# A change to a kernel

A Trainium2 kernel in raw Bass. Each change is traced through the code before it is run; then its result is given, and at the end why.

## The inputs

From the reference program:

~~~python
D_MODEL = 1024
BATCH = 1
SEQ = 256
DEPTH = 2
HEAD_DIM = 64
NSA_HEADS = 8
NSA_KV_HEADS = 2
NSA_GROUP = NSA_HEADS // NSA_KV_HEADS
MOBA_HEADS = 8
MIX_WIDTH = (NSA_HEADS + MOBA_HEADS) * HEAD_DIM
ROT_DIM = HEAD_DIM // 4
ROPE_THETA = 500000.0
CMP_LEN = 32
CMP_STRIDE = 16
CMP_HIDDEN = 256
SLC_BLOCK = 64
SLC_TOPN = 16
WINDOW = 512
MOBA_BLOCK = 256
MOBA_TOPK = 3
Q_BLOCK = 128
SLC_CHUNK = 128
MOBA_CHUNK = 32
D_FF = 2816
EPS = 1e-6
NEG = -1e30
FORCE_BONUS = 1e4
NSA_Q_COLS = NSA_HEADS * HEAD_DIM
NSA_KV_COLS = 3 * 2 * NSA_KV_HEADS * HEAD_DIM
NSA_GATE_COLS = NSA_HEADS * 3
MOBA_COLS = 3 * MOBA_HEADS * HEAD_DIM
IN_COLS = NSA_Q_COLS + NSA_KV_COLS + NSA_GATE_COLS + MOBA_COLS
A_HEADS = 8
IDX_HEADS = 4
IDX_DIM = 64
TOPK_MAX = 256
B_HEADS = 4
B_VDIM = 2 * HEAD_DIM
D_A = A_HEADS * HEAD_DIM
D_B = B_HEADS * B_VDIM
FFN_HIDDEN = -(-8 * D_MODEL // (3 * 256)) * 256
ROPE_THETA_2 = 10000.0
DENSE_Q_BLOCK = 128
SPARSE_Q_BLOCK = 32
POS_OFFSET_MAX = 4096
def setup_inputs(seed=0):
    out = dict(first_inputs(seed))
    for name, value in second_inputs(seed + 1).items():
        if name != "x":
            out[name + "_2"] = value
    return out
def setup_inputs(seed=0):
    import zlib
    import numpy as np
    out = dict(_drawn_inputs(seed))
    spreads = {}
    factors = {'pos_ck': 4.485,
     'norm_ffn2': 2.704,
     'a_q_norm_2': 8.0,
     'a_k_norm_2': 8.0,
     'idx_k_norm_2': 3.909,
     'b_q_norm_2': 6.398,
     'b_k_norm_2': 6.788,
     'b_subln_2': 3.718,
     'ffn_norm_2': 2.725}
    for name, (base, spread) in spreads.items():
        noise = np.random.default_rng([zlib.crc32(name.encode()), seed]).standard_normal(out[name].shape)
        drawn = base * np.exp(spread * noise) if base else spread * noise
        out[name] = __import__('jax').numpy.asarray(drawn.astype(out[name].dtype))
    for name, factor in factors.items():
        out[name] = (out[name] * factor).astype(out[name].dtype)
    return out
~~~

## The kernel

This version passes the check below. Parts that the changes do not touch are left out, as marked.

~~~python
import math
from contextlib import ExitStack
import concourse.bass as bass
from concourse import mybir
import numpy as np
ALU = mybir.AluOpType
ACT = mybir.ActivationFunctionType
AX = mybir.AxisListType
F32 = mybir.dt.float32
F32R = mybir.dt.float32r
I32 = mybir.dt.int32
P = 128
SEQ = 256
TT_ = SEQ // P
DM = 1024
KC = DM // P
# ... lines 17 to 19 left out
DEPTH = 2
# ... lines 21 to 27 left out
WIN2 = [(1536, 324), (1860, 512), (2372, 512), (0, 512), (2884, 512), (512, 512), (1024, 512)] + \
# ... lines 29 to 39 left out
P2_WIN = 0
P2_UP = P2_WIN + 2 * len(WIN2)
# ... lines 42 to 45 left out
TJ1, TJ2 = 11, 10
# ... lines 47 to 55 left out
class Stream:
    def __init__(self, l, units, base_units, base_slots, before):
        self.l, self.units, self.base, self.base_slots, self.before = l, units, base_units, base_slots, before
# ... lines 59 to 63 left out
    def used(self, p, it=0):
        return self.index(p, it) + 1 + SLOTS
# ... lines 66 to 71 left out
def build(nc, I, out):
    L = DEPTH
    with ExitStack() as ctx:
        def sb(name, shape, dt=F32):
            return ctx.enter_context(nc.sbuf_tensor(name, shape, dt))
        def sem(name):
            return ctx.enter_context(nc.semaphore(name))
        raw = sb("raw", [P, SLOTS, UNIT])
        w_hi = sb("w_hi", [P, SLOTS, UNIT], F32R)
        w_lo = sb("w_lo", [P, SLOTS, UNIT], F32R)
        x = sb("x", [P, 2, DM])
# ... lines 83 to 108 stand in the diff
        with ExitStack() as r:
            def rb(name, shape, dt=F32):
                return r.enter_context(nc.sbuf_tensor(name, shape, dt))
            proj1 = rb("proj1", [P, 2, IN1])
# ... lines 113 to 120 left out
        with ExitStack() as r:
            proj2 = rb("proj2", [P, 2, IN2])
            tt2 = rb("tt2", [P, 11, SEQ])
        with ExitStack() as r:
            before_tt2 = rb("before_tt2", [P, 2 * IN2])
# ... lines 126 to 131 stand in the diff
            w_k2 = r.enter_context(nc.sbuf_tensor("w_k2", [P, 2, 2, DH], F32))
            w_v2 = r.enter_context(nc.sbuf_tensor("w_v2", [P, 2, DH], F32))
            h1T = r.enter_context(nc.sbuf_tensor("h1T", [P, 2, 30], F32))
        with ExitStack() as r:
            par2 = r.enter_context(nc.sbuf_tensor("par2", [P, 706], F32))
        par_end = sb("par_end", [P, 720])
        kcT = sb("kcT", [P, 2, 16])
        gates1 = sb("gates1", [P, 2, 24])
        cmp_max = sb("cmp_max", [P, 16])
        pos_i = sb("pos_i", [P, 2], I32)
        pos_f = sb("pos_f", [P, 2])
        inv_f = sb("inv_f", [P, 32])
        cs2 = sb("cs2", [P, 2, 2, 32])
        rg = sb("rg", [P, 5, 4, 2, 32])
# ... lines 146 to 148 left out
        iw = sb("iw", [P, 2, 4])
# ... lines 150 to 162 left out
        ps = ctx.enter_context(nc.psum_tensor("ps", [P, 8, 512], F32))
        loaded = [sem(f"loaded{s}") for s in range(SLOTS)]
        units_hi = sem("units_hi")
        units_split = sem("units_split")
        units_used = sem("units_used")
# ... lines 168 to 171 left out
        params2_loaded = sem("params2_loaded")
# ... lines 173 to 178 left out
        x_ready = sem("x_ready")
# ... lines 180 to 194 left out
        proj_act = sem("proj_act")
        proj_dve = sem("proj_dve")
# ... lines 197 to 227 left out
        pair_out = sem("pair_out")
        outT_hi = sem("outT_hi")
        outT_ready = sem("outT_ready")
        c_evac = sem("c_evac")
# ... lines 232 to 237 stand in the diff
        lam_exp = sem("lam_exp")
        tables_ready = sem("tables_ready")
        par_free = sem("par_free")
        head_sq = sem("head_sq")
# ... lines 242 to 254 left out
        def heads(ap, n):
            return ap.unsqueeze(ap.ndim - 1).broadcast_to(list(ap.shape[:-1]) + [n, ap.shape[-1]])
# ... lines 257 to 290 left out
        BANK2 = ((0, 1), (2, 3), (0, 1), (2, 3)) + ((0, 1), ) * 7
# ... lines 292 to 304 left out
        def _(sp):
# ... lines 306 to 350 left out
            sp.dma_start(head_mask[:, :], I["head_mask"]).then_inc(setup_loaded, 16)
            sp.dma_start(rot1[:, :, :], I["rot1"].rearrange("(i p) n -> p i n", p=P)).then_inc(setup_loaded, 16)
# ... lines 353 to 383 left out
            with sp.Fori(0, L) as l:
                st = stream2(l)
                sp.wait_ge(c_evac, 2 * L + 1)
                sp.wait_ge(par_free, l + 1)
                at = 0
                for name, m in (("a_q_norm_2", 64), ("a_k_norm_2", 64), ("idx_k_norm_2", 64), ("b_q_norm_2", 64),
# ... lines 390 to 393 left out
                    sp.dma_start(par2[:, at:at + m], src.broadcast_to([P, m])).then_inc(params2_loaded, 16)
# ... lines 395 to 407 left out
            for i in range(2):
                sp.wait_ge(x_ready, 2 * (7 + 2 * L) + i + 1)
# ... lines 410 to 412 left out
        def _(pool):
# ... lines 414 to 429 left out
            with pool.Fori(0, L) as l:
                def projected(n):
                    pool.wait_ge(proj_act, l * len(WIN1) + n)
                    pool.wait_ge(proj_dve, l * len(WIN1) + n)
# ... lines 434 to 454 left out
                pool.wait_ge(tj_done, l * TJ1 + 4)
# ... lines 456 to 466 left out
            with pool.Fori(0, L) as l:
                def rotate2(c0, n, tabs, scale=None):
# ... lines 469 to 471 left out
                    nc.gpsimd.tensor_tensor(t1, x2, heads(tabs[1], n), ALU.mult)
                    nc.gpsimd.tensor_tensor(t2, x1, heads(tabs[3], n), ALU.mult)
                    nc.gpsimd.drain()
                    if scale is not None:
                        pool.wait_ge(head_sq, scale[1])
                    nc.gpsimd.tensor_tensor(x1, x1, heads(tabs[0], n), ALU.mult)
                    nc.gpsimd.tensor_tensor(x2, x2, heads(tabs[2], n), ALU.mult)
                    nc.gpsimd.drain()
                    nc.gpsimd.tensor_tensor(x1, x1, t1, ALU.subtract)
                    nc.gpsimd.tensor_tensor(x2, x2, t2, ALU.add)
                    nc.gpsimd.drain()
                    if scale is not None:
                        pool.wait_ge(head_scale, scale[1])
# ... lines 485 to 493 stand in the diff
                    rotate2(c0, w, [rg[:, g, k] for k in range(4)],
                            (ms[:, m0:m0 + 2 * w].rearrange("p (i h) -> p i h", i=2), l * 5 + q + 1))
                    if q == 0:
                        nc.gpsimd.tensor_copy(twice2, heads(proj2[:, :, 1792:1856], 2))
# ... lines 498 to 501 left out
                for i in range(2):
                    nc.gpsimd.tensor_tensor(proj2[:, i, 2884:3396], xn[:, i, 512:1024], xn[:, i, 512:1024], ALU.mult)
                nc.gpsimd.drain()
                pool.sem_inc(yb_sq, 1)
                for i in range(2):
                    nc.gpsimd.tensor_tensor(yb[:, i], yb[:, i], heads(par2[:, 320:448], 4), ALU.mult)
# ... lines 508 to 515 left out
        def _(act):
            def split(st, p, it=0, m=None, c=4):
                s = p % SLOTS
                act.wait_ge(loaded[s], st.loads(p, it))
                act.wait_ge(units_used, st.freed(p, it))
                src, dst = raw[:, s, :], w_hi[:, s, :]
                if m is not None:
                    src, dst = (a.rearrange("p (c n) -> p c n", c=c)[:, :, 0:m] for a in (src, dst))
                nc.scalar.activation(dst, src, ACT.Copy).then_inc(units_hi, 1)
            def norm(X):
                for i in range(2):
                    act.wait_ge(x_ready, X * 2 + (i + 1))
                    nc.scalar.activation(xn[:, i, :], x[:, i, :], ACT.Square, accum_out=ss[:, i:i + 1])
                nc.scalar.drain()
                act.sem_inc(squares, 1)
            def root(X):
                act.wait_ge(mean_sq, X + 1)
                nc.scalar.activation(rstd[:, :], ss[:, :], ACT.Sqrt).then_inc(roots, 1)
                act.wait_ge(rstd_ready, X + 1)
            def stage(S, gain=None, parts=PARTS, first=0, banks=STAGE_BANKS):
                for n, (i, g) in enumerate(parts, first):
# ... lines 537 to 541 left out
                    else:
                        for c in range(4):
                            o = nc.scalar.activation(aT_hi[:, 4 * g + c, tok], bank[:, c], ACT.Copy,
                                                     scale=gain_l[:, gain, 4 * g + c:4 * g + c + 1])
                    o.then_inc(stage_hi, 1)
            def ffn(st, F, X, p0, nxt):
                norm(X)
                def tile(t, pt, it=0, first=False):
# ... lines 550 to 553 left out
                    act.wait_ge(units_used, st.used(pt + 1, it))
                    b = pt // 2 - p0 // 2
                    for i in range(2):
                        o = nc.scalar.activation(sil[:, b % 2, i], ps[:, 2 * (b % 2) + i, 0:256], ACT.Silu,
                                                 scale=rstd[:, i:i + 1])
# ... lines 559 to 576 left out
            def tj(T, k, dst, bank, sign=1.0):
                act.wait_ge(tj_done, T + k + 1)
                nc.scalar.activation(dst, ps[:, bank, 0:dst.shape[1] * SEQ]
                                     .rearrange("p (c n) -> p c n", n=SEQ), ACT.Copy, scale=sign).then_inc(tj_act, 1)
            for n in range(2):
                act.wait_ge(rope_arg, n + 1)
                nc.scalar.activation(cs2[:, n, :, :], att[:, 64 * n:64 * n + 64].rearrange("p (i f) -> p i f", i=2),
                                     ACT.Sin).then_inc(rope_sin, 1)
            with act.Fori(0, L) as l:
# ... lines 586 to 593 left out
                T, J, O = l * TJ1, l * PAIRS1, l * 4
                def evac(n):
                    c0, m = WIN1[n]
                    act.wait_ge(tile_half, l * 6 + (n + 1))
                    dst, src = proj1[:, 0, c0:c0 + m], ps[:, BANK1[n][0], 0:m]
                    if n == 1:
                        dst, src = paired(dst), src.rearrange("p (g r d) -> p g r d", g=2, d=DH)
                    nc.scalar.activation(dst, src, ACT.Copy, scale=rstd[:, 0:1]).then_inc(proj_act, 1)
                def item(k):
                    tj(T, k, tt1[:, ITEM1[k]:ITEM1[k] + 2, :], TBANK1[k], -1.0 if k in NEGATED1 else 1.0)
                def exps(k):
                    for e in range(2):
                        act.wait_ge(pair_masked, (J + k) * 4 + (2 * e + 2))
                        for i, (c, n) in enumerate(((0, P), (P, 2 * P))):
                            nc.scalar.activation(pair_p[:, k % 2, e, c:c + n], pair_p[:, k % 2, e, c:c + n], ACT.Exp,
                                                 bias=pair_max[:, k % 2, e, i:i + 1], scale=-1.0,
                                                 accum_out=pair_sums[:, k % 2, e, i:i + 1])
                        nc.scalar.drain()
                        act.sem_inc(pair_exp, 1)
                def probs_turned(k):
                    act.wait_ge(pair_T, (J + k) * 2 + 1)
                    if k >= 2:
                        act.wait_ge(pair_out, J + (k - 1))
                    nc.scalar.activation(pair_pT[k % 2][:, 0, :], ps[:, 6, 0:384], ACT.Copy).then_inc(pair_T_act, 1)
                def out_hi(n, bank, c0, m):
                    nc.scalar.activation(aT_hi[:, n:n + m // SEQ, :], ps[:, bank, c0:c0 + m]
                                         .rearrange("p (c t) -> p c t", t=SEQ), ACT.Copy).then_inc(outT_hi, 1)
# ... lines 621 to 640 left out
                act.wait_ge(proj_dve, l * 6 + 3)
# ... lines 642 to 661 left out
                act.wait_ge(units_used, st.used(P1_CK + 3))
# ... lines 663 to 671 left out
                nc.scalar.activation(flat_cex, flat_csc, ACT.Exp, scale=DH ** -0.5).then_inc(c_exp, 1)
# ... lines 673 to 678 left out
                nc.scalar.activation(pcT[:, 0:P], ps[:, 6, 384:512], ACT.Copy).then_inc(cT_ready_act, 1)
# ... lines 680 to 695 left out
                probs_turned(11)
# ... lines 697 to 701 left out
            norm(6)
            root(6)
            with act.Fori(0, L) as l:
                st = stream2(l)
                split(st, 0)
                act.wait_ge(gain_l_ready, l + L + 1)
# ... lines 708 to 714 stand in the diff
                    split(st, P2_WIN + 2 * n + j, 0, WIN2[n][1])
                def evac(n):
                    c0, m = WIN2[n]
# ... lines 718 to 727 stand in the diff
                    else:
                        for i in range(2):
                            nc.scalar.activation(squares2[:, 64 * i:64 * i + 64], proj2[:, i, c0:c0 + DH], ACT.Square,
                                                 accum_out=ms[:, m0 + i:m0 + i + 1])
                        nc.scalar.drain()
                        act.sem_inc(head_sq, 1)
                def head_roots(q):
                    n, c0, m0, _ = HEAD_NORMS[q]
                    v = ms[:, m0:m0 + (2 if q == 0 else 16)]
                    act.wait_ge(head_ms, l * 5 + q + 1)
                    nc.scalar.activation(v, v, ACT.Sqrt).then_inc(head_root, 1)
                def item(k):
                    tj(T, k, items2(ITEM2[k], len(TJOBS2[k])), TBANK2[k], -1.0 if k in NEGATED2 else 1.0)
# ... lines 741 to 746 left out
                def exps(k):
                    for e in range(2):
                        act.wait_ge(pair_masked, (J + k) * 4 + (2 * e + 2))
                        for i, (c, n) in enumerate(((0, P), (P, 2 * P))):
                            nc.scalar.activation(pair_p[:, k % 2, e, c:c + n], pair_p[:, k % 2, e, c:c + n], ACT.Exp,
                                                 bias=pair_max[:, k % 2, e, i:i + 1], scale=-1.0,
                                                 accum_out=pair_sums[:, k % 2, e, i:i + 1])
                        nc.scalar.drain()
                        act.sem_inc(pair_exp, 1)
                def probs_turned(k):
                    act.wait_ge(pair_T, (J + k) * 2 + 1)
                    if k >= 2:
                        act.wait_ge(pair_out, J + (k - 1))
                    nc.scalar.activation(pair_pT[k % 2][:, 0, :], ps[:, 6, 0:384], ACT.Copy).then_inc(pair_T_act, 1)
                def diff_out(k):
                    act.wait_ge(pair_out, J + (k + 1))
                    nc.scalar.activation(xn[:, :, 512 + P * k:512 + P * k + P],
                                         ps[:, 2, 0:2 * P].rearrange("p (i d) -> p i d", i=2), ACT.Copy)\
                        .then_inc(diff_evac, 1)
                def sparse_hi(h):
                    act.wait_ge(pair_out, J + (2 * h + 6))
                    nc.scalar.activation(ya_hi[:, 2 * h:2 * h + 2, :],
                                         ps[:, 2 + h, :].rearrange("p (c t) -> p c t", t=SEQ), ACT.Copy)\
                        .then_inc(outT_hi, 1)
                def gate(c0):
# ... lines 772 to 857 stand in the diff
                split(st, P2_OUT + 1)
                split(st, P2_OUT + 2)
                stage(B + 6, parts=((0, 1), (1, 1)), first=2, banks=STAGE_BANKS_UP)
# ... lines 861 to 866 left out
        def _(dve):
            V = nc.vector
            def split(st, p, it=0, m=None, c=4):
                s = p % SLOTS
                dve.wait_ge(units_hi, st.index(p, it) + 1)
                a, h, o = raw[:, s, :], w_hi[:, s, :].bitcast(F32), w_lo[:, s, :]
                if m is not None:
                    a, h, o = (v.rearrange("p (c n) -> p c n", c=c)[:, :, 0:m] for v in (a, h, o))
                V.tensor_tensor(o, a, h, ALU.subtract).then_inc(units_split, 1)
            def norm(X):
                dve.wait_ge(squares, X + 1)
                V.tensor_scalar(ss[:, :], ss[:, :], 1.0 / DM, EPS, ALU.mult, ALU.add).then_inc(mean_sq, 1)
                dve.wait_ge(roots, X + 1)
                V.reciprocal(rstd[:, :], rstd[:, :]).then_inc(rstd_ready, 1)
                V.drain()
# ... lines 882 to 895 left out
            def residual(st, R, p_last, scale, S=None, gain=None, src=((0, 1), (2, 3)), banks=STAGE_BANKS):
                for i in range(2):
                    if i == 0:
                        dve.wait_ge(down_done, R + 1)
                    else:
                        dve.wait_ge(units_used, st.used(p_last))
# ... lines 902 to 904 left out
                    o.then_inc(x_ready, 1)
# ... lines 906 to 937 left out
            def tj(T, k, dst, bank, sign=1.0):
                dve.wait_ge(tj_done, T + k + 1)
# ... lines 940 to 973 left out
            dve.wait_ge(rope_sin, 2)
            dve.wait_ge(setup_loaded, 16 * 9)
            dve.wait_ge(gains_T, 1)
            V.tensor_copy(gain_cols[:, :], ps[:, 0, 0:80]).then_inc(gains_ready, 1)
            V.drain()
            dve.sem_inc(x_ready, 2)
            with dve.Fori(0, L) as l:
# ... lines 981 to 993 left out
                T, J, O = l * TJ1, l * PAIRS1, l * 4
                def evac(n):
                    c0, m = WIN1[n]
                    dve.wait_ge(units_used, st.used(win1_unit(n) + 1))
                    dst, src = proj1[:, 1, c0:c0 + m], ps[:, BANK1[n][1], 0:m]
                    if n == 1:
                        dst, src = paired(dst), src.rearrange("p (g r d) -> p g r d", g=2, d=DH)
                    V.tensor_scalar(dst, src, rstd[:, 1:2], None, ALU.mult).then_inc(proj_dve, 1)
                def item(k):
                    tj(T, k, tt1[:, ITEM1[k]:ITEM1[k] + 2, :], TBANK1[k], -1.0 if k in NEGATED1 else 1.0)
                def flatten(k):
                    dve.wait_ge(tj_done, T + k + 1)
# ... lines 1006 to 1027 left out
                def probs(k):
                    dve.wait_ge(pair_exp, (J + k) * 2 + 2)
                    V.reciprocal(factor[:, 2 * (k % 2):2 * (k % 2) + 2, :], sums[:, 2 * (k % 2):2 * (k % 2) + 2, :])
                    V.drain()
                    gates = pair1(k)[3]
                    for e in range(2):
                        for i, (c, n) in enumerate(((0, P), (P, 2 * P))):
                            q = pair_p[:, k % 2, e, c:c + n]
                            f = pair_factor[:, k % 2, e, i:i + 1]
                            if gates is None:
                                o = V.tensor_scalar(q, q, f, None, ALU.mult)
                            else:
                                o = V.tensor_scalar(q, q, f, gates1[:, i, gates[e]:gates[e] + 1], ALU.mult, ALU.mult)
                    o.then_inc(pair_probs, 1)
                def probs_turned(k):
                    dve.wait_ge(pair_T, (J + k) * 2 + 2)
                    if k >= 2:
                        dve.wait_ge(pair_out, J + (k - 1))
                    V.tensor_copy(pair_pT[k % 2][:, 1, :], ps[:, 7, 0:384]).then_inc(pair_T_dve, 1)
# ... lines 1047 to 1117 left out
                V.tensor_tensor(vc_heads[:, :, :, :].rearrange("p m g d -> p (m g) d"), heads(ps[:, 7, 416:480], 8),
                                lanes(head_mask[:, :], DH), ALU.mult).then_inc(kv_c_ready, 1)
# ... lines 1120 to 1183 left out
            norm(6)
            dve.wait_ge(final_gain_loaded, 16)
            for i in range(2):
                V.scalar_tensor_tensor(x[:, i, :], x[:, i, :], rstd[:, i:i + 1], row_gain, ALU.mult, ALU.mult)\
                    .then_inc(x_ready, 1)
            with dve.Fori(0, L) as l:
                st = stream2(l)
                for k in range(2):
                    V.tensor_copy(gain_l[:, k, :], gain_cols[:, bass.ds(l * KC + 48 + 16 * k, KC)])
                V.drain()
                dve.sem_inc(gain_l_ready, 1)
                split(st, 0)
# ... lines 1196 to 1208 stand in the diff
                V.drain()
# ... lines 1210 to 1224 stand in the diff
                        dve.wait_ge(tile_half, l * 11 + (12 + n + 1))
                    else:
# ... lines 1227 to 1233 stand in the diff
                    v = ms[:, m0:m0 + (2 if q == 0 else 16)]
                    dve.wait_ge(head_sq, l * 5 + q + 1)
                    if q != 0:
                        V.tensor_reduce(v, squares2.rearrange("p (h d) -> p h d", d=DH), AX.X, ALU.add)
                        V.drain()
                    V.tensor_scalar(v, v, 1.0 / DH, EPS, ALU.mult, ALU.add).then_inc(head_ms, 1)
                def head_scales(q):
                    n, c0, m0, _ = HEAD_NORMS[q]
                    v = ms[:, m0:m0 + (2 if q == 0 else 16)]
                    dve.wait_ge(head_root, l * 5 + q + 1)
                    V.reciprocal(v, v).then_inc(head_scale, 1)
                def item(k):
                    tj(T, k, items2(ITEM2[k], len(TJOBS2[k])), TBANK2[k], -1.0 if k in NEGATED2 else 1.0)
                def index_score(h):
                    dve.wait_ge(idx_relu, l * 4 + h + 1)
                    for i, (c, n) in enumerate(((0, P), (P, 2 * P))):
                        V.scalar_tensor_tensor(score[:, c:c + n], relu[:, h % 2, c:c + n], iw[:, i, h:h + 1],
                                               (causal if h == 0 else score)[:, c:c + n], ALU.mult,
                                               ALU.subtract if h == 0 else ALU.add)
                    V.drain()
                    dve.sem_inc(idx_used, 1)
                def best(rounds):
                    for _ in range(rounds):
                        for i, (c, n) in enumerate(((0, P), (P, 2 * P))):
                            V.max(m8[:, i, :], score[:, c:c + n])
                        V.drain()
                        for i, (c, n) in enumerate(((0, P), (P, 2 * P))):
                            V.match_replace(score[:, c:c + n], m8[:, i, :], score[:, c:c + n], TAKEN)
                        V.drain()
# ... lines 1263 to 1273 left out
                def probs(k):
# ... lines 1275 to 1291 left out
                def probs_turned(k):
                    dve.wait_ge(pair_T, (J + k) * 2 + 2)
                    if k >= 6:
                        dve.wait_ge(pair_out, J + (k - 1))
                    V.tensor_copy(pair_pT[k % 2][:, 1, :], ps[:, 7, 0:384]).then_inc(pair_T_dve, 1)
# ... lines 1297 to 1304 left out
                def up_a(n):
                    dve.wait_ge(units_used, st.used(P2_UP + 2 * n))
# ... lines 1307 to 1309 left out
                def up_b(n):
                    dve.wait_ge(gates2_ready, l * 2 + 2)
                    for i in range(2):
                        if i == 0:
                            dve.wait_ge(up_half_done, l * 2 + (n + 1))
                        else:
                            dve.wait_ge(units_used, st.used(P2_UP + 2 * n + 1))
                        gb = gated(n, i, 1)
                        V.drain()
                        V.tensor_tensor(xn[:, i, 512 * n:512 * n + 512],
# ... lines 1320 to 1392 stand in the diff
                gate(7, 0)
                split(st, P2_WIN + 17)
                gate(7, 1)
                probs(4)
                masked(5)
                split(st, P2_WIN + 18)
                probs_turned(4)
                probs(5)
                masked(6)
                gate(8, 0)
                split(st, P2_WIN + 19)
                gate(8, 1)
                probs_turned(5)
# ... lines 1406 to 1446 left out
        def _(pe):
# ... lines 1448 to 1465 left out
            def full_k(st, S, pt, it, banks, m, beside=None, before=None, half=None):
                for j in range(2):
                    p = pt + j
                    split_ready(st, p, it)
                    for i in range(2):
# ... lines 1471 to 1474 left out
                        for c in range(4):
# ... lines 1476 to 1479 left out
                            if i == 1 and c == 3:
                                o.then_inc(units_used, 1)
                            if half is not None and (j, i, c) == (1, 0, 3):
                                o.then_inc(half, 1)
# ... lines 1484 to 1503 left out
            def ffn(st, F, S, p0, X, nxt=None, banks=STAGE_BANKS):
# ... lines 1505 to 1529 left out
                for u in range(U_DOWN):
# ... lines 1531 to 1535 left out
                    o.then_inc(units_used, 1)
# ... lines 1537 to 1549 left out
            pe.sem_inc(units_used, SLOTS)
            pe.wait_ge(consts_ready, 1)
            pe.wait_ge(setup_loaded, 16 * 9)
            nc.tensor.transpose(ps[:, 0, 0:80], gain_rows[:, :], ident[0:80, 0:80]).then_inc(gains_T, 1)
            with pe.Fori(0, L) as l:
# ... lines 1555 to 1557 left out
                T, J, O, W = l * TJ1, l * PAIRS1, l * 4, l * 6
                def projected(n):
                    pe.wait_ge(proj_act, W + n)
                    pe.wait_ge(proj_dve, W + n)
# ... lines 1562 to 1594 left out
                def tile(n, beside=None, before=None):
                    full_k(st, l * STAGES1 + 4 if n == 0 else None, win1_unit(n), 0, BANK1[n], WIN1[n][1], beside, before,
                           half=tile_half)
                def beside_kv(j, k):
                    if (j, k) == (0, 1):
# ... lines 1600 to 1602 left out
                        nc.tensor.transpose(ps[:, 3, 0:32], pos_rows[:, :], ident[0:32, 0:32]).then_inc(pos_T, 1)
# ... lines 1604 to 1627 left out
                tile(2, beside_g, lambda i: pe.wait_ge(proj_dve if i else proj_act, W + 1))
                tile(3, beside_mq, lambda i: pe.wait_ge(proj_dve if i else proj_act, W + 2))
# ... lines 1630 to 1640 left out
                for u in range(4):
                    p = P1_CK + u
                    split_ready(st, p)
                    for c in range(4):
                        k = 4 * u + c
                        for n, (h, lo) in enumerate(((kflat_hi, kflat_lo), (vflat_hi, vflat_lo))):
# ... lines 1647 to 1653 left out
                            if c == 3 and n == 1:
                                o.then_inc(units_used, 1)
# ... lines 1656 to 1733 left out
                tile(5, beside_mv, lambda i: pe.wait_ge(proj_dve if i else proj_act, W + 5))
# ... lines 1735 to 1738 left out
                def out_half(u, half, banks, beside, by_token=True):
# ... lines 1740 to 1745 left out
                    for at, (i, c) in enumerate(order):
                        if u == 0 and c == 0:
                            pe.wait_ge(proj_dve if i else proj_act, W + 6)
# ... lines 1749 to 1756 left out
                        if at == 7:
                            o.then_inc(units_used, 1)
# ... lines 1759 to 1789 left out
                out_half(2, 1, n0, lambda at: None, by_token=False)
                out_half(3, 1, n1, lambda at: stage(x, x_ready, l * 3 + 2, 0, STAGE_BANKS_FFN2) if at == 6 else None)
                ffn(st, l * 2 + 1, l * STAGES1 + 8, P1_FFN2, l * 3 + 2, banks=STAGE_BANKS_FFN2)
# ... lines 1793 to 1799 stand in the diff
                def copied(a, d):
                    if a:
                        pe.wait_ge(tj_act, A + a)
                    if d:
                        pe.wait_ge(tj_dve, D + d)
                def turn(ks):
                    tjobs(T, ks, TJOBS2, proj2, lambda k: TBANK2[k])
                def free_banks(n):
                    if n < 2:
                        return None
# ... lines 1810 to 1816 stand in the diff
                            pe.wait_ge(gate_first, l * 4 + (m - 6))
                    return wait
                def index_scores(h0):
                    for i, (c, n) in enumerate(((0, P), (P, 2 * P))):
# ... lines 1821 to 1836 left out
                def pair_turn(k):
# ... lines 1838 to 1840 left out
                    if k > 4:
                        pe.wait_ge(pair_T_dve, l * 4 + (PAIRS1 * L + k - 4))
# ... lines 1843 to 1856 left out
                def sparse_pv(k):
                    pe.wait_ge(pair_T_act, J + (k + 1))
                    pe.wait_ge(pair_T_dve, l * 4 + (PAIRS1 * L + k - 3))
# ... lines 1860 to 1883 left out
                def beside_bv(at):
                    if at == 2:
                        rotated(2)
                        copied(2, 2)
                        turn((4, 5))
                    if at == 6:
# ... lines 1890 to 1920 stand in the diff
                        rotated(4)
                        copied(4, 4)
                        turn((8, 9))
# ... lines 1924 to 1926 left out
                def beside_g1(at):
                    if at == 0:
                        pair_qk(5)
                    if at == 4:
# ... lines 1931 to 1938 stand in the diff
                def beside_g2(at):
                    if at == 4:
                        pair_qk(7)
# ... lines 1942 to 1950 left out
                first = second_half(x, x_ready, l * 2 + 7)
# ... lines 1952 to 1957 left out
                def up(u, hi, lo, k0, ready, beside):
# ... lines 1959 to 1969 left out
                    o.then_inc(units_used, 1)
# ... lines 1971 to 1978 left out
                def beside_a0(at):
                    if at == 2:
                        pe.wait_ge(yb_ready, l + 1)
                        pe.wait_ge(pair_T_act, J + 8)
                        pe.wait_ge(pair_T_dve, l * 4 + (PAIRS1 * L + 4))
# ... lines 1984 to 2005 left out
                for u in range(U_OUT):
# ... lines 2007 to 2012 left out
                    o.then_inc(units_used, 1)
# ... lines 2014 to 2042 left out
~~~

## The check

Each version is built for the chip and then run in the instruction-level simulator with its race detector on. The run must end, and the outputs must be finite and agree with the reference within bounds. A version can fail by a data race, a semaphore race, a deadlock, NaN or inf, wrong values, a read of memory that it has not written, or a refusal by the build. The simulator fills memory that was never written with NaN and refuses most reads of bytes that still belong to an earlier tile. The race detector takes semaphore waits and drains, with what follows from them, as order. Queue order serves between TensorE's matmuls and transposes, except in the row-tile case below; on another engine it does not order a compute instruction's write after an earlier compute instruction's read, whatever the distance. It also counts as data races, when nothing orders them, two engines on one PSUM bank and 32-partition quadrant, reads included; two matmuls from different row tiles of one tiling mode into one bank and quadrant; and two Pool instructions in which different Q7 cores both read or both write the same 16 partitions, the cores being counted from each operand's start partition. A wait on an engine's compute instruction covers its earlier compute instructions. Most reads of SBUF or PSUM bytes last written under another tensor's name are refused, padding included.

## Change 1, to the kernel above

~~~diff
--- before.py
+++ after.py
@@ -83,26 +83,6 @@
         xn = sb("xn", [P, 2, DM])
         aT_hi = sb("aT_hi", [P, KC, SEQ], F32R)
         aT_lo = sb("aT_lo", [P, KC, SEQ], F32R)
-        att = sb("att", [P, 2304])
-        ident = sb("ident", [P, P])
-        causal = sb("causal", [P, 384])
-        cmask = sb("cmask", [P, 2, 16])
-        cvalid = sb("cvalid", [P, 2, 16])
-        head_mask = sb("head_mask", [P, 8])
-        gain_rows = sb("gain_rows", [80, P])
-        gain_cols = sb("gain_cols", [P, 80])
-        gain_l = sb("gain_l", [P, 3, KC])
-        ss = sb("ss", [P, 2])
-        rstd = sb("rstd", [P, 2])
-        rot1 = sb("rot1", [P, 2, 16])
-        neg_max = sb("neg_max", [P, 4, 2])
-        sums = sb("sums", [P, 4, 2])
-        with ExitStack() as r:
-            row_rot = r.enter_context(nc.sbuf_tensor("row_rot", [P, 4, 2, 8, 8], F32))
-        with ExitStack() as r:
-            score = r.enter_context(nc.sbuf_tensor("score", [P, 384], F32))
-        rot_end = sb("rot_end", [P, 512])
-        factor = sb("factor", [P, 4, 2])
         with ExitStack() as r:
             gT_hi = r.enter_context(nc.sbuf_tensor("gT_hi", [P, 2 * FT, SEQ], F32R))
             gT_lo = r.enter_context(nc.sbuf_tensor("gT_lo", [P, 2 * FT, SEQ], F32R))
@@ -126,6 +106,26 @@
             ya_hi = rb("ya_hi", [P, 4, SEQ], F32R)
             ya_lo = rb("ya_lo", [P, 4, SEQ], F32R)
         region_end = sb("region_end", [P, 13800])
+        att = sb("att", [P, 2304])
+        ident = sb("ident", [P, P])
+        causal = sb("causal", [P, 384])
+        cmask = sb("cmask", [P, 2, 16])
+        cvalid = sb("cvalid", [P, 2, 16])
+        head_mask = sb("head_mask", [P, 8])
+        gain_rows = sb("gain_rows", [80, P])
+        gain_cols = sb("gain_cols", [P, 80])
+        gain_l = sb("gain_l", [P, 3, KC])
+        ss = sb("ss", [P, 2])
+        rstd = sb("rstd", [P, 2])
+        rot1 = sb("rot1", [P, 2, 16])
+        neg_max = sb("neg_max", [P, 4, 2])
+        sums = sb("sums", [P, 4, 2])
+        with ExitStack() as r:
+            row_rot = r.enter_context(nc.sbuf_tensor("row_rot", [P, 4, 2, 8, 8], F32))
+        with ExitStack() as r:
+            score = r.enter_context(nc.sbuf_tensor("score", [P, 384], F32))
+        rot_end = sb("rot_end", [P, 512])
+        factor = sb("factor", [P, 4, 2])
         with ExitStack() as r:
             pos_rows = r.enter_context(nc.sbuf_tensor("pos_rows", [32, P], F32))
             posT = r.enter_context(nc.sbuf_tensor("posT", [P, 32], F32))
@@ -232,6 +232,7 @@
         gates_done = sem("gates_done")
         diff_evac = sem("diff_evac")
         gate_first = sem("gate_first")
+        tile_done = sem("tile_done")
         rope_arg = sem("rope_arg")
         rope_sin = sem("rope_sin")
         lam_sums = sem("lam_sums")
@@ -485,9 +486,17 @@
                         for i in range(2):
                             nc.gpsimd.tensor_tensor(a[:, i], a[:, i], lanes(scale[0][:, i, :], DH), ALU.mult)
                         nc.gpsimd.drain()
+                pool.wait_ge(x_ready, 2 * 8)
+                pool.wait_ge(rope_sin, 2)
+                pool.wait_ge(params2_loaded, (l + 1) * 128)
+                for n in (2, 3, 4, 0, 1):
+                    g = par2[:, 64 * n:64 * n + 64]
+                    for k, (trig, half) in enumerate(((0, 0), (1, 1), (0, 1), (1, 0))):
+                        nc.gpsimd.tensor_tensor(rg[:, n, k], cs2[:, trig],
+                                                heads(g[:, 32 * half:32 * half + 32], 2), ALU.mult)
+                nc.gpsimd.drain()
                 for q, (n, c0, m0, g) in enumerate(HEAD_NORMS):
-                    pool.wait_ge(proj_act, l * 7 + (12 + n + 1))
-                    pool.wait_ge(proj_dve, l * 11 + (12 + n + 1))
+                    pool.wait_ge(tile_done, l * 11 + (n + 1))
                     if q == 0:
                         rotate2(1536, 4, [cs2[:, 0], cs2[:, 1], cs2[:, 0], cs2[:, 1]])
                     w = 1 if q == 0 else 8
@@ -708,7 +717,7 @@
                 B = l * STAGES2 + STAGES1 * L
                 stage(B, 0)
                 split(st, 1)
-                X, W, T = l * 2 + 7, l * 11 + 12, l * TJ2 + TJ1 * L
+                X, W, T = l * 2 + 7, l * 11, l * TJ2 + TJ1 * L
                 J, O = l * PAIRS2 + PAIRS1 * L, l * 2 + 4 * L
                 norm(X)
                 def win_split(n, j):
@@ -718,10 +727,12 @@
                     act.wait_ge(tile_half, l * 11 + (12 + n + 1))
                     nc.scalar.activation(proj2[:, 0, c0:c0 + m], ps[:, BANK2[n][0], 0:m], ACT.Copy,
                                          scale=rstd[:, 0:1]).then_inc(proj_act, 1)
+                    act.wait_ge(units_used, st.used(P2_WIN + 2 * n + 1))
+                    nc.scalar.activation(proj2[:, 1, c0:c0 + m], ps[:, BANK2[n][1], 0:m], ACT.Copy,
+                                         scale=rstd[:, 1:2]).then_inc(tile_done, 1)
                 def head_squares(q):
                     n, c0, m0, _ = HEAD_NORMS[q]
                     nc.scalar.drain()
-                    act.wait_ge(proj_dve, W + (n + 1))
                     if q != 0:
                         nc.scalar.activation(squares2.rearrange("p (i n) -> p i n", i=2),
                                              proj2[:, :, c0:c0 + 512], ACT.Square).then_inc(head_sq, 1)
@@ -772,86 +783,89 @@
                     nc.scalar.activation(proj2[:, :, c0:c0 + DM], proj2[:, :, c0:c0 + DM], ACT.Sigmoid)\
                         .then_inc(gates2_ready, 1)
                 win_split(1, 0)
+                root(X)
                 win_split(1, 1)
-                root(X)
+                win_split(2, 0)
                 evac(0)
                 head_squares(0)
+                head_roots(0)
                 act.wait_ge(lam_sums, l + 1)
                 nc.scalar.activation(lam[:, 0:2], lam[:, 0:2], ACT.Exp).then_inc(lam_exp, 1)
-                win_split(2, 0)
-                head_roots(0)
                 win_split(2, 1)
+                win_split(3, 0)
                 evac(1)
                 head_squares(1)
-                win_split(3, 0)
+                win_split(3, 1)
                 head_roots(1)
                 item(0)
-                win_split(3, 1)
+                win_split(4, 0)
                 index_relu(0)
                 index_relu(1)
                 evac(2)
                 head_squares(2)
                 index_relu(2)
                 index_relu(3)
-                win_split(4, 0)
+                win_split(4, 1)
                 head_roots(2)
                 item(2)
-                win_split(4, 1)
+                win_split(5, 0)
                 evac(3)
                 head_squares(3)
                 item(4)
-                win_split(5, 0)
+                win_split(5, 1)
                 head_roots(3)
                 exps(0)
-                win_split(5, 1)
+                win_split(6, 0)
+                exps(1)
                 evac(4)
-                exps(1)
                 probs_turned(0)
-                win_split(6, 0)
+                win_split(6, 1)
+                diff_out(0)
                 exps(2)
-                diff_out(0)
                 probs_turned(1)
-                win_split(6, 1)
+                split(st, P2_WIN + 14)
                 exps(3)
                 diff_out(1)
-                probs_turned(2)
                 evac(5)
                 head_squares(4)
+                probs_turned(2)
+                split(st, P2_WIN + 15)
+                head_roots(4)
                 item(6)
-                split(st, P2_WIN + 14)
-                head_roots(4)
                 diff_out(2)
                 probs_turned(3)
-                split(st, P2_WIN + 15)
+                split(st, P2_WIN + 16)
                 diff_out(3)
                 evac(6)
                 item(8)
-                split(st, P2_WIN + 16)
+                split(st, P2_WIN + 17)
                 exps(4)
-                split(st, P2_WIN + 17)
+                split(st, P2_WIN + 18)
                 exps(5)
+                split(st, P2_WIN + 19)
+                probs_turned(4)
+                exps(6)
                 split(st, P2_WIN + 18)
                 probs_turned(4)
                 exps(6)
-                split(st, P2_WIN + 19)
                 probs_turned(5)
+                split(st, P2_WIN + 20)
                 exps(7)
+                sparse_hi(0)
+                split(st, P2_WIN + 21)
+                probs_turned(6)
                 act.wait_ge(yb_ms, l + 1)
                 nc.scalar.activation(ms[:, 0:8], ms[:, 0:8], ACT.Sqrt).then_inc(yb_root, 1)
-                split(st, P2_WIN + 20)
-                sparse_hi(0)
-                probs_turned(6)
-                act.wait_ge(proj_dve, W + 9)
+                split(st, P2_UP)
+                probs_turned(7)
+                act.wait_ge(tile_done, W + 9)
                 gate(GATES2)
-                split(st, P2_WIN + 21)
-                probs_turned(7)
-                split(st, P2_UP)
+                split(st, P2_UP + 1)
                 sparse_hi(1)
-                split(st, P2_UP + 1)
+                split(st, P2_UP + 2)
                 stage(B + 4, parts=((0, 1), (1, 1)), banks=STAGE_BANKS_YB)
-                act.wait_ge(proj_dve, W + 11)
+                act.wait_ge(tile_done, W + 11)
                 gate(GATES2 + DM)
-                split(st, P2_UP + 2)
                 split(st, P2_UP + 3)
                 split(st, P2_OUT)
                 stage(B + 6, parts=((0, 0), (1, 0)), banks=STAGE_BANKS_UP)
@@ -1196,13 +1210,7 @@
                 B = l * STAGES2 + STAGES1 * L
                 stage(B, 0)
                 split(st, 1)
-                def gain_tables(n):
-                    g = par2[:, 64 * n:64 * n + 64]
-                    for k, (trig, half) in enumerate(((0, 0), (1, 1), (0, 1), (1, 0))):
-                        V.tensor_tensor(rg[:, n, k], cs2[:, trig],
-                                        heads(g[:, 32 * half:32 * half + 32], 2), ALU.mult)
                 dve.wait_ge(params2_loaded, (l + 1) * 128)
-                gain_tables(2)
                 dl = par2[:, 448:704].rearrange("p (a b d) -> p a b d", a=2, b=2)
                 V.tensor_tensor(score[:, 0:128].rearrange("p (a d) -> p a d", a=2), dl[:, :, 0, :], dl[:, :, 1, :],
                                 ALU.mult)
@@ -1210,15 +1218,10 @@
                 V.tensor_reduce(lam[:, 0:2], score[:, 0:128].rearrange("p (a d) -> p a d", a=2), AX.X, ALU.add)\
                     .then_inc(lam_sums, 1)
                 V.tensor_scalar(par2[:, 320:448], par2[:, 320:448], par2[:, 705:706], None, ALU.mult)
-                X, W, T = l * 2 + 7, l * 11 + 12, l * TJ2 + TJ1 * L
+                X, W, T = l * 2 + 7, l * 11, l * TJ2 + TJ1 * L
                 J, O, A = l * PAIRS2 + PAIRS1 * L, l * 2 + 4 * L, l * 4 + (PAIRS1 * L - 4)
                 def win_split(n, j):
                     split(st, P2_WIN + 2 * n + j, 0, WIN2[n][1])
-                def evac(n):
-                    c0, m = WIN2[n]
-                    dve.wait_ge(units_used, st.used(P2_WIN + 2 * n + 1))
-                    V.tensor_scalar(proj2[:, 1, c0:c0 + m], ps[:, BANK2[n][1], 0:m], rstd[:, 1:2], None,
-                                    ALU.mult).then_inc(proj_dve, 1)
                 def gate(n, i):
                     c0, m = WIN2[n]
                     if i == 0:
@@ -1227,7 +1230,7 @@
                         dve.wait_ge(units_used, st.used(P2_WIN + 2 * n + 1))
                     V.scalar_tensor_tensor(proj2[:, i, c0:c0 + m], ps[:, BANK2[n][i], :], rstd[:, i:i + 1],
                                            proj2[:, 1, c0:c0 + m], ALU.mult, ALU.add)\
-                        .then_inc(proj_dve if i else gate_first, 1)
+                        .then_inc(tile_done if i else gate_first, 1)
                     V.drain()
                 def head_sums(q):
                     n, c0, m0, _ = HEAD_NORMS[q]
@@ -1320,73 +1323,65 @@
                                         proj2[:, i, GATES2 + 512 * n:GATES2 + 512 * n + 512], gb, ALU.add)\
                             .then_inc(xn_ready, 1)
                 win_split(1, 0)
+                norm(X)
                 win_split(1, 1)
-                norm(X)
-                evac(0)
+                win_split(2, 0)
                 head_sums(0)
-                for n in (3, 4, 0, 1):
-                    gain_tables(n)
+                dve.wait_ge(tile_done, W + 1)
+                V.tensor_scalar(iw[:, 0, :], proj2[:, 0, 1856:1860], 0.5, None, ALU.mult)
+                V.tensor_scalar(iw[:, 1, :], proj2[:, 1, 1856:1860], 0.5, None, ALU.mult)
+                head_scales(0)
+                win_split(2, 1)
                 dve.wait_ge(lam_exp, l + 1)
                 V.tensor_tensor(lam[:, 2:3], lam[:, 1:2], lam[:, 0:1], ALU.subtract)
                 V.drain()
                 V.tensor_tensor(lam[:, 2:3], lam[:, 2:3], par2[:, 704:705], ALU.subtract)
-                V.tensor_scalar(iw[:, 0, :], proj2[:, 0, 1856:1860], 0.5, None, ALU.mult)
-                V.tensor_scalar(iw[:, 1, :], proj2[:, 1, 1856:1860], 0.5, None, ALU.mult)
-                win_split(2, 0)
-                head_scales(0)
-                win_split(2, 1)
-                evac(1)
+                win_split(3, 0)
                 head_sums(1)
-                win_split(3, 0)
-                head_scales(1)
                 item(1)
                 win_split(3, 1)
+                head_scales(1)
+                win_split(4, 0)
                 index_score(0)
                 index_score(1)
-                evac(2)
+                index_score(2)
                 head_sums(2)
-                index_score(2)
                 index_score(3)
-                win_split(4, 0)
+                item(3)
+                win_split(4, 1)
                 head_scales(2)
-                item(3)
                 best(2)
-                win_split(4, 1)
-                evac(3)
+                win_split(5, 0)
                 head_sums(3)
+                item(5)
                 best(1)
-                item(5)
-                win_split(5, 0)
+                win_split(5, 1)
                 head_scales(3)
                 masked(0)
                 best(1)
-                win_split(5, 1)
+                win_split(6, 0)
                 probs(0)
                 masked(1)
-                evac(4)
-                win_split(6, 0)
+                best(1)
+                win_split(6, 1)
                 probs(1)
                 masked(2)
-                best(1)
-                win_split(6, 1)
+                split(st, P2_WIN + 14)
                 probs(2)
                 masked(3)
-                evac(5)
+                best(1)
                 head_sums(4)
+                split(st, P2_WIN + 15)
+                probs(3)
                 item(7)
-                best(1)
-                probs(3)
                 head_scales(4)
-                split(st, P2_WIN + 14)
                 best(2)
-                split(st, P2_WIN + 15)
-                evac(6)
+                split(st, P2_WIN + 16)
                 V.tensor_scalar(score[:, :], score[:, :], TAKEN, -NEG, ALU.not_equal, ALU.mult)
                 V.drain()
                 V.tensor_tensor(score[:, :], score[:, :], causal[:, :], ALU.add)
                 V.drain()
                 item(9)
-                split(st, P2_WIN + 16)
                 masked(4)
                 dve.wait_ge(bias_loaded, (l + 1) * 16)
                 dve.wait_ge(rot_ready, l * 5 + (4 * L + 5))
@@ -1793,7 +1788,7 @@
             with pe.Fori(0, L) as l:
                 st = stream2(l)
                 stage(x, x_ready, l * 2 + 7, 0)
-                T, W, A, D = l * TJ2 + TJ1 * L, l * 11 + 12, l * 5 + 10, l * 5 + 12
+                T, W, A, D = l * TJ2 + TJ1 * L, l * 11, l * 5 + 10, l * 5 + 12
                 B, J, O = l * STAGES2 + STAGES1 * L, l * PAIRS2 + PAIRS1 * L, l * 2 + 4 * L
                 def rotated(q):
                     pe.wait_ge(rot_ready, l * 5 + (4 * L + q + 1))
@@ -1810,7 +1805,7 @@
                     m = n - 1 if n >= 5 else n - 2
                     def wait(i):
                         if i == 1:
-                            pe.wait_ge(proj_dve, W + m + 1)
+                            pe.wait_ge(tile_done, W + m + 1)
                         elif m < 7:
                             pe.wait_ge(proj_act, l * 7 + (12 + m + 1))
                         else:
@@ -1890,31 +1885,30 @@
                         copied(3, 3)
                         pe.wait_ge(idx_relu, l * 4 + 4)
                         pair_qk(0)
-                    if at == 12:
+                    if at == 13:
                         pair_qk(1)
                     if at == 15:
                         pair_turn(0)
                 def beside_ak(at):
-                    if at == 3:
+                    if at == 4:
                         pair_qk(2)
-                        pe.wait_ge(proj_act, l * 7 + (12 + 5))
-                        pe.wait_ge(proj_dve, W + 5)
+                        pe.wait_ge(tile_done, W + 5)
                         diff_pv(0)
-                    if at == 6:
+                    if at == 8:
                         pair_turn(1)
-                    if at == 10:
+                    if at == 12:
                         pair_qk(3)
                         diff_pv(1)
-                    if at == 13:
+                def beside_av(at):
+                    if at == 0:
                         pair_turn(2)
-                def beside_av(at):
-                    if at == 2:
+                    if at == 3:
                         rotated(3)
                         turn((6, 7))
                         diff_pv(2)
-                    if at == 5:
+                    if at == 6:
                         pair_turn(3)
-                    if at == 10:
+                    if at == 11:
                         diff_pv(3)
                 def beside_g0(at):
                     if at == 2:
@@ -1931,8 +1925,7 @@
                         pair_turn(4)
                     if at == 10:
                         pair_qk(6)
-                        pe.wait_ge(proj_act, l * 7 + (12 + 7))
-                        pe.wait_ge(proj_dve, W + 7)
+                        pe.wait_ge(tile_done, W + 7)
                         sparse_pv(4)
                     if at == 14:
                         pair_turn(5)
~~~

### Trace

1. Hunks in order.
- SBUF: att, ident, causal through factor move behind region_end. Names and shapes stay the same.
- New semaphore tile_done.
- Pool builds rg from cs2 and par2, then waits tile_done in place of proj_act and proj_dve.
- ACT: W = l*11. evac(n) now empties both banks and increments tile_done. The proj_dve wait leaves head_squares.
- ACT schedule reordered: splits of units 2 to 23, exps, probs_turned, gates.
- DVE: gain_tables and evac removed, gate(n,1) increments tile_done, schedule reordered.
- PE: W = l*11, bank waits on tile_done, beside_* positions moved.

2. Layout. The same tensors are allocated and only their order changes, so the total does not grow apart from possible alignment. The aliases inside `with ExitStack() as r` blocks keep their own successors (row_rot and score under rot_end). No new overlap follows from the move.

3. Can tile_done be met by different increments? ACT gives 1 to 7 (evac 0..6) and DVE gives 8 to 11 (gate 7..10, i=1). Tile 7 on PE has m = n-1 = 6 and waits `tile_done, W + m + 1` = W+7, so gate(7,1), which needs tile 7, follows evac(6). In the next layer, evac(0) on ACT follows its own `act.wait_ge(tile_done, W + 11)`. Order is closed; l=1 starts at 11, matching W.

4. Second half of evac on ACT. It waits `units_used, st.used(P2_WIN + 2 * n + 1)`, the last matmul of tile n, then reads BANK2[n][1]. rstd is covered by root(X), which waits rstd_ready and stands before evac(0). The next tile that writes that bank waits W+m+1. For n=2, m=0, W+1: evac(0). For n=5, m=4, W+5: evac(4). The removed proj_dve wait in head_squares covered DVE's half, which ACT now writes itself; `nc.scalar.drain()` stands before the read.

5. DVE reads of proj2 for iw: `dve.wait_ge(tile_done, W + 1)` precedes them. `head_sums(0)` waits head_sq. Closed.

6. Pool tables. par2 is covered by `params2_loaded, (l + 1) * 128`, cs2's Sin by rope_sin 2, and x_ready 16 needs DVE's phase-one work. Operands are [P,2,32], all SBUF, and a drain follows before rotate2 reads rg. par_free's increment is left out, so reuse of par2 in layer 1 cannot be judged from it.

7. Early ordering, could a split block ahead of an evac? ACT places unit 12 before evac(4). A slot count of 2 would need unit 10 used, and tile 5 waits evac(4): a cycle. With 3 slots, unit 9 of tile 4 is enough. SLOTS is left out, so this stays unclaimed; the trace goes on for 3 or more.

8. best rounds on DVE: before 2+1+1+1+1+2 = 8, after 2+1+1+1+1+2 = 8. The count holds.

9. ACT schedule around units 16 to 21, assembled from added and kept lines:
split 16, diff_out(3), evac(6), item(8), split 17, exps(4), split 18, exps(5), split 19, probs_turned(4), exps(6), split 18, probs_turned(4), exps(6), probs_turned(5), split 20, exps(7), sparse_hi(0), split 21.
The kept lines `split(st, P2_WIN + 18)`, `probs_turned(4)`, `exps(6)` remain after the added split 19, probs_turned(4), exps(6). Three calls therefore run twice. DVE's printed list has split 17, 18, 19 once each and probs_turned(4) once.

10. Does anything hold back the second split 18? It waits `loaded[s]` >= loads(18) and `units_used` >= freed(18). Both were met by the first call, and semaphores only grow here, so both pass at once. It then writes `w_hi[:, s, :]` for the slot of unit 18 again.

11. Who reads that slot? PE's tile 9 reads unit 18 after split_ready, which DVE's single split 18 satisfies. Tile 9's bank waits concern gate(7) and gate(8), which are DVE work. pair_turn(5) at position 14 of the tile before needs probs(5), reached from exps(5). No printed PE wait before unit 18 needs an ACT instruction after the first exps(6). In the other direction, ACT waits neither on used(18) nor on anything later. So ACT's rewrite of w_hi and PE's matmul reads of w_hi are unordered.

12. DVE's read of w_hi in its first split 18: ACT's first exps(6) waits masked(6), which comes after DVE split 18, so that pair is probably ordered. It is not the fault.

13. Counts. units_hi equals index(19)+1 after split 19, and the repeat makes it index(19)+2 = index(20)+1. DVE's split 20 waits exactly `st.index(p, it) + 1`, so it may read w_hi for unit 20 before ACT's real split 20 writes it. Every later DVE split is one early too, a second data race. The increments come from one engine, so the wait itself is not the race.

14. Repeated exps(6): if the first results are intact, pair_p slot 0 gets exp(pair_max - exp(...)), wrong numbers. pair_exp gains two, so DVE's probs(6) can pass after the first exps(6) while ACT rewrites pair_p. The repeated probs_turned(4) rewrites `pair_pT[0][:, 0, :]` while PE's sparse_pv(4), released by the first increment, reads it. That is again unordered.

15. Does a deadlock come first? Extra increments only release waits. Placing unit 19 before probs_turned(4) needs unit 16 used with 3 slots, and PE reaches that before sparse_pv(4) at position 10 (inside unit 17). With 2 slots it would hang, but that number is not printed.

16. Weighing. The repeated block is certain on every schedule, in layer 0 already, and its unordered accesses on w_hi, pair_pT and pair_p are what the detector looks for. Wrong values would follow later. The forecast is a data race first, with a hang the alternative if slots are scarce.

Verdict before the run: it fails with a data race (chance of passing: 3 in 100).

### Result

The version failed with a data race.

~~~text
RaceCondition: Single-core race (core 0)
READ(raw) without proper synchronization with prior op WRITE(raw) that updates loaded2 to 1520, but this READ only waited on loaded2 >= 1504. The prior op is SDMA packets on HWDGE queue of SP (qSPDynamicHW) engines 0,1,2,3,4,5,6,7,8,9,10,11,12,13,14,15 (#419 on engine 0).
Prior Instruction I-1059 :  SP DMACopy out=[dt.float32@raw_set+5120:[[8192, 128], [512, 2], [1, 512]], R64[SP_bcreg0_lo:SP_bcreg0_hi]] in=[dt.float32@in_w_up_a_2_set:R[SP_tmp_1057][[1024, 128], [131072, 2], [1, 512]], R64[SP_bcreg0_lo:SP_bcreg0_hi]] queue=qSPDynamicHW mode=Copy oob_is_err=True cce_op=AluOpType.bypass single_packet=False ant_dge_precooked=True  update:S[loaded2]+=16
Current Instruction I-3349 : ACT Activation wait:S[units_used]>=R[Activation_tmp_3291] out=[dt.float32r@w_hi_set+4096:[[8192, 128], [1, 2048]]] in=[dt.float32@raw_set+4096:[[8192, 128], [1, 2048]], 0, 1, 0] func=ActivationFunctionType.Copy  update:S[units_hi]++1
~~~

## Trying a fix

Steps 9 to 11 found it. `loaded2 >= 1504` is the wait of ACT's repeated `split(st, P2_WIN + 18)`, I-3349. SP's I-1059 reloads slot 2 of `raw` from w_up_a_2 and brings `loaded2` to 1520. ACT must run those three calls once.

~~~diff
--- before.py
+++ after.py
@@ -846,7 +846,4 @@
                 probs_turned(4)
                 exps(6)
-                split(st, P2_WIN + 18)
-                probs_turned(4)
-                exps(6)
                 probs_turned(5)
                 split(st, P2_WIN + 20)
~~~

With one split 18, one probs_turned(4) and one exps(6), ACT's increments of units_hi, pair_T_act and pair_exp again match DVE's and PE's waits, and slot 2 is not read after its reload. The message's row of 8192 elements over units of 2048 gives four slots, so split 19 needs only unit 15 before probs_turned(4). The remaining risk is an unprinted wait on proj_dve or a reordered buffer reuse that the first race hid. Chance of passing: 84 in 100.

The patched version passed the check.

The run bears out that the three repeated calls were the fault, and the patch cures it. It adds no order and keeps the rest of the change; no hunk was tested alone, and the patched version was not run on a chip. "Steps 9 to 11 found it" holds for the repeat: the reported pair on `raw` is in none of them. "split 19 needs only unit 15": it also waits for `loaded[s]`. "not read after its reload": `split(st, P2_UP)` reads it, for unit 22.

## Why change 1 failed

The rule behind the message: a read of DMA-written bytes must be ordered after that DMA's completion, by waits or drains or what follows from them, or precede that DMA by some order. Before the change each engine split unit 18 once, and both splits came before SP's refill, likely through a wait of SP's that is left out. The repeat had neither protection: its own wait is for the older load.

A chip could go wrong too. The Trainium skill's page "Trainium Architecture — The Big Picture" says that engines synchronize only through semaphores, so mixed or wrong-unit weights could enter `w_hi`. The extra `units_hi` increment also releases later DVE splits one early.

The trace in hindsight. Steps 9 and 10 decided it: the repeated `split(st, P2_WIN + 18)` and its already met waits. The trace reached the faulty lines but not the reported pair. It followed `w_hi` and `units_hi` and never asked whether `raw` slot 2 had been refilled for unit 22. Step 1 lists "splits of units 2 to 23", but `split(st, P2_UP + 2)`, unit 24, moves too. Four slots settle the doubt in steps 7 and 15: their two-slot hangs do not arise. Step 6 left the reuse of `par2` open over a left-out `par_free` increment; the patched version keeps that hunk and passes. Step 14 gives a wrong reason for `probs(6)`: its wait, `pair_exp` at `(J + k) * 2 + 2`, is met by the first `exps(6)` alone, and the two extra increments release `probs(7)` early instead. The further faults of steps 11, 13 and 14 (`w_hi`, the early DVE split, `pair_pT`, `pair_p`) were not run separately. The patched version has none of them, since the repeat is gone.

To carry over. When a change reorders a hand-written schedule over a slot ring, assemble the final list and check that each engine handles each unit once. A repeated call passes its old waits and reads a slot that may already be refilling for the unit SLOTS later.
